# Rework of the helper that isolates loop-valued semaphore waits on the SP and Pool queues of the expert stage

A Trainium2 kernel in raw Bass, reviewed for correctness before it was run.

## The reference

~~~python
import math
import jax, jax.numpy as jnp
from jax import lax
import numpy as np
D_MODEL = 1024
BATCH = 1
SEQ = 1024
DEPTH = 1
DEC_BATCH = 1
DEC_SEQ = 64
PAST_LEN = 2048
CHUNK = 64
Q_BLOCK = 128
EPS = 1e-6
NEG_INF = -1e30
SSM_WIDTH = D_MODEL // 2
SSM_GROUP = 16
SSM_GROUPS = SSM_WIDTH // SSM_GROUP
SSM_STATE = 64
DT_MIN = 0.001
DT_MAX = 0.1
N_HEADS = 8
HEAD_DIM = 64
ATTN_WIDTH = N_HEADS * HEAD_DIM
IDX_HEADS = 8
IDX_DIM = 32
IDX_WEIGHT_SCALE = (IDX_HEADS * IDX_DIM) ** -0.5
TOPK_MAX = 256
N_GROUPS = 4
EXPERTS_PER_GROUP = 4
N_EXPERTS = N_GROUPS * EXPERTS_PER_GROUP
EXPERT_DIM = 256
TOP_K_IN_GROUP = 2
IN_SPLITS = (SSM_WIDTH, ATTN_WIDTH, HEAD_DIM, HEAD_DIM, IDX_HEADS * IDX_DIM, IDX_DIM, IDX_HEADS, D_MODEL, D_MODEL)
IN_WIDTH = sum(IN_SPLITS)
IN_OFFSETS = tuple(int(o) for o in np.cumsum(IN_SPLITS)[:-1])
kernel_name = 'chunk_causal_s5_dsa_hmoe_step'
def rms_norm(x, gain=None):
    x32 = x.astype(jnp.float32)
    y = x32 * lax.rsqrt(jnp.mean(x32 * x32, axis=-1, keepdims=True) + EPS)
    if gain is not None:
        y = y * gain.astype(jnp.float32)
    return y.astype(x.dtype)
def _complex_affine_combine(e1, e2):
    a1r, a1i, b1r, b1i = e1
    a2r, a2i, b2r, b2i = e2
    return (a1r * a2r - a1i * a2i,
            a1r * a2i + a1i * a2r,
            a2r * b1r - a2i * b1i + b2r,
            a2r * b1i + a2i * b1r + b2i)
def s5_scan(u, a_re, a_im, log_dt, b_re, b_im, c_re, c_im, d_skip, h0_re, h0_im):
    bsz, t_len, _ = u.shape
    f32 = jnp.float32
    ug = u.astype(f32).reshape(bsz, t_len, SSM_GROUPS, SSM_GROUP)
    ar = a_re.astype(f32)
    ai = a_im.astype(f32)
    dt = jnp.exp(log_dt.astype(f32))[:, None]
    decay = jnp.exp(ar * dt)
    lam_re = decay * jnp.cos(ai * dt)
    lam_im = decay * jnp.sin(ai * dt)
    den = ar * ar + ai * ai
    num_re = lam_re - 1.0
    coef_re = (num_re * ar + lam_im * ai) / den
    coef_im = (lam_im * ar - num_re * ai) / den
    br = b_re.astype(f32)
    bi = b_im.astype(f32)
    bb_re = coef_re[..., None] * br - coef_im[..., None] * bi
    bb_im = coef_re[..., None] * bi + coef_im[..., None] * br
    x_re = jnp.einsum('gpj,btgj->btgp', bb_re, ug)
    x_im = jnp.einsum('gpj,btgj->btgp', bb_im, ug)
    if h0_re is not None:
        hr0 = h0_re.astype(f32)
        hi0 = h0_im.astype(f32)
        x_re = x_re.at[:, 0].add(lam_re * hr0 - lam_im * hi0)
        x_im = x_im.at[:, 0].add(lam_re * hi0 + lam_im * hr0)
    lr = jnp.broadcast_to(lam_re, x_re.shape)
    li = jnp.broadcast_to(lam_im, x_im.shape)
    _, _, h_re, h_im = lax.associative_scan(_complex_affine_combine, (lr, li, x_re, x_im), axis=1)
    y = (jnp.einsum('gjp,btgp->btgj', c_re.astype(f32), h_re)
         - jnp.einsum('gjp,btgp->btgj', c_im.astype(f32), h_im)
         + d_skip.astype(f32).reshape(SSM_GROUPS, SSM_GROUP) * ug)
    return y.reshape(bsz, t_len, SSM_WIDTH).astype(u.dtype), h_re[:, -1], h_im[:, -1]
def dsa_block(q, qi, wi, q_pos, k, v, ki, k_pos, top_k):
    f32 = jnp.float32
    idx_dot = jnp.einsum('bthi,bsi->bths', qi, ki)
    score = jnp.einsum('bth,bths->bts', wi.astype(f32), jax.nn.relu(idx_dot).astype(f32))
    q_chunk = q_pos // CHUNK
    admissible = (k_pos[None, :] // CHUNK) <= q_chunk[:, None]
    score = jnp.where(admissible[None], score, NEG_INF)
    _, sel = lax.top_k(score, top_k)
    gather = jax.vmap(lambda rows, ids: rows[ids])
    k_sel = gather(k, sel)
    v_sel = gather(v, sel)
    valid = (k_pos[sel] // CHUNK) <= q_chunk[None, :, None]
    logits = jnp.einsum('bthd,btjd->bthj', q, k_sel).astype(f32) * HEAD_DIM ** -0.5
    logits = jnp.where(valid[:, :, None, :], logits, NEG_INF)
    probs = jax.nn.softmax(logits, axis=-1).astype(v.dtype)
    return jnp.einsum('bthj,btjd->bthd', probs, v_sel)
def dsa_prompt(q, k, v, qi, ki, wi):
    bsz, seq_len = k.shape[0], k.shape[1]
    top_k = min(TOPK_MAX, seq_len // 4)
    pos = jnp.arange(seq_len, dtype=jnp.int32)
    n_blk = seq_len // Q_BLOCK
    def to_blocks(t):
        return jnp.swapaxes(t.reshape((bsz, n_blk, Q_BLOCK) + t.shape[2:]), 0, 1)
    def body(args):
        qb, qib, wib, pb = args
        return dsa_block(qb, qib, wib, pb, k, v, ki, pos, top_k)
    out = lax.map(body, (to_blocks(q), to_blocks(qi), to_blocks(wi), pos.reshape(n_blk, Q_BLOCK)))
    return jnp.swapaxes(out, 0, 1).reshape(bsz, seq_len, N_HEADS, HEAD_DIM)
def dsa_step(q, k, v, qi, ki, wi, past_k, past_v, past_ki):
    past_len = past_k.shape[1]
    t_len = q.shape[1]
    k_all = jnp.concatenate([past_k, k], axis=1)
    v_all = jnp.concatenate([past_v, v], axis=1)
    ki_all = jnp.concatenate([past_ki, ki], axis=1)
    total = past_len + t_len
    top_k = min(TOPK_MAX, total // 4)
    k_pos = jnp.arange(total, dtype=jnp.int32)
    q_pos = past_len + jnp.arange(t_len, dtype=jnp.int32)
    return dsa_block(q, qi, wi, q_pos, k_all, v_all, ki_all, k_pos, top_k)
def hier_moe(h, w_rg, b_rg, w_re, b_re, w_gate, w_up, w_down):
    shp = h.shape
    f32 = jnp.float32
    t = h.reshape(-1, D_MODEL)
    g_logits = (t @ w_rg + b_rg).astype(f32)
    g_prob = jax.nn.softmax(g_logits, axis=-1)
    g_idx = jnp.argmax(g_logits, axis=-1)
    g_w = jnp.take_along_axis(g_prob, g_idx[:, None], axis=-1)
    e_logits = (t @ w_re + b_re).astype(f32).reshape(-1, N_GROUPS, EXPERTS_PER_GROUP)
    e_in = jnp.take_along_axis(e_logits, g_idx[:, None, None], axis=1)[:, 0]
    top_v, top_i = lax.top_k(e_in, TOP_K_IN_GROUP)
    top_w = jax.nn.softmax(top_v, axis=-1) * g_w
    eid = g_idx[:, None] * EXPERTS_PER_GROUP + top_i
    combine = jnp.sum(jax.nn.one_hot(eid, N_EXPERTS, dtype=f32) * top_w[..., None], axis=1)
    hid = jax.nn.silu(jnp.einsum('nd,edf->nef', t, w_gate)) * jnp.einsum('nd,edf->nef', t, w_up)
    out = jnp.einsum('nef,efd->nd', hid * combine[..., None].astype(hid.dtype), w_down)
    return out.reshape(shp)
def hybrid_layer(x, c, lw, past):
    (w_ada, b_ada, w_in, a_re, a_im, log_dt, sb_re, sb_im, sc_re, sc_im, d_skip, w_glu,
     q_gain, k_gain, kidx_gain, w_attn_out, w_out,
     w_rg, b_rg, w_re, b_re, w_gate, w_up, w_down) = lw
    bsz, t_len, _ = x.shape
    mod = jax.nn.silu(c) @ w_ada + b_ada
    sh1, sc1, g1, sh2, sc2, g2 = jnp.split(mod[:, None, :], 6, axis=-1)
    h = rms_norm(x) * (1.0 + sc1) + sh1
    proj = h @ w_in
    u, q, k, v, qi, ki, wi, gate_a, gate_b = jnp.split(proj, IN_OFFSETS, axis=-1)
    q = rms_norm(q.reshape(bsz, t_len, N_HEADS, HEAD_DIM), q_gain)
    k = rms_norm(k, k_gain)
    qi = qi.reshape(bsz, t_len, IDX_HEADS, IDX_DIM)
    ki = rms_norm(ki, kidx_gain)
    wi = wi * IDX_WEIGHT_SCALE
    if past is None:
        y_ssm, s_re, s_im = s5_scan(u, a_re, a_im, log_dt, sb_re, sb_im, sc_re, sc_im, d_skip, None, None)
        attn = dsa_prompt(q, k, v, qi, ki, wi)
    else:
        past_k, past_v, past_ki, h0_re, h0_im = past
        y_ssm, s_re, s_im = s5_scan(u, a_re, a_im, log_dt, sb_re, sb_im, sc_re, sc_im, d_skip, h0_re, h0_im)
        attn = dsa_step(q, k, v, qi, ki, wi, past_k, past_v, past_ki)
    z = jax.nn.gelu(y_ssm)
    glu_val, glu_gate = jnp.split(z @ w_glu, 2, axis=-1)
    out_a = glu_val * jax.nn.sigmoid(glu_gate)
    out_b = attn.reshape(bsz, t_len, ATTN_WIDTH) @ w_attn_out
    merged = jax.nn.sigmoid(gate_a) * out_a + jax.nn.sigmoid(gate_b) * out_b
    x = x + g1 * (merged @ w_out)
    h2 = rms_norm(x) * (1.0 + sc2) + sh2
    x = x + g2 * hier_moe(h2, w_rg, b_rg, w_re, b_re, w_gate, w_up, w_down)
    return x, k, v, ki, s_re, s_im
def setup_inputs(seed: int = 0) -> dict:
    key = jax.random.key(seed)
    ks = jax.random.split(key, 40)
    f32 = jnp.float32
    def nrm(i, shape, scale):
        return jax.random.normal(ks[i], shape, f32) * scale
    G, P, J = SSM_GROUPS, SSM_STATE, SSM_GROUP
    return {
        'x_prompt': nrm(0, (BATCH, SEQ, D_MODEL), 1.0),
        'x_sample': nrm(1, (DEC_BATCH, DEC_SEQ, D_MODEL), 1.0),
        'cache_k': nrm(2, (DEPTH, DEC_BATCH, PAST_LEN, HEAD_DIM), 1.0),
        'cache_v': nrm(3, (DEPTH, DEC_BATCH, PAST_LEN, HEAD_DIM), 1.0),
        'cache_kidx': nrm(4, (DEPTH, DEC_BATCH, PAST_LEN, IDX_DIM), 1.0),
        'state_ssm_re': nrm(5, (DEPTH, DEC_BATCH, G, P), 0.3),
        'state_ssm_im': nrm(6, (DEPTH, DEC_BATCH, G, P), 0.3),
        'c_prompt': nrm(7, (BATCH, D_MODEL), 1.0),
        'c_sample': nrm(8, (DEC_BATCH, D_MODEL), 1.0),
        'w_ada': nrm(9, (DEPTH, D_MODEL, 6 * D_MODEL), D_MODEL ** -0.5),
        'b_ada': nrm(10, (DEPTH, 6 * D_MODEL), 0.02),
        'w_in': nrm(11, (DEPTH, D_MODEL, IN_WIDTH), D_MODEL ** -0.5),
        'ssm_a_re': -0.5 + nrm(12, (DEPTH, G, P), 0.01),
        'ssm_a_im': jnp.pi * jnp.arange(P, dtype=f32) + nrm(13, (DEPTH, G, P), 0.01),
        'ssm_log_dt': jax.random.uniform(ks[14], (DEPTH, G), f32, math.log(DT_MIN), math.log(DT_MAX)),
        'ssm_b_re': nrm(15, (DEPTH, G, P, J), (2 * J) ** -0.5),
        'ssm_b_im': nrm(16, (DEPTH, G, P, J), (2 * J) ** -0.5),
        'ssm_c_re': nrm(17, (DEPTH, G, J, P), P ** -0.5),
        'ssm_c_im': nrm(18, (DEPTH, G, J, P), P ** -0.5),
        'ssm_d': nrm(19, (DEPTH, SSM_WIDTH), 0.5),
        'w_glu': nrm(20, (DEPTH, SSM_WIDTH, 2 * D_MODEL), SSM_WIDTH ** -0.5),
        'q_gain': 1.0 + nrm(21, (DEPTH, HEAD_DIM), 0.02),
        'k_gain': 1.0 + nrm(22, (DEPTH, HEAD_DIM), 0.02),
        'kidx_gain': 1.0 + nrm(23, (DEPTH, IDX_DIM), 0.02),
        'w_attn_out': nrm(24, (DEPTH, ATTN_WIDTH, D_MODEL), ATTN_WIDTH ** -0.5),
        'w_out': nrm(25, (DEPTH, D_MODEL, D_MODEL), D_MODEL ** -0.5),
        'w_route_group': nrm(26, (DEPTH, D_MODEL, N_GROUPS), D_MODEL ** -0.5),
        'b_route_group': nrm(27, (DEPTH, N_GROUPS), 0.01),
        'w_route_expert': nrm(28, (DEPTH, D_MODEL, N_EXPERTS), D_MODEL ** -0.5),
        'b_route_expert': nrm(29, (DEPTH, N_EXPERTS), 0.01),
        'w_gate': nrm(30, (DEPTH, N_EXPERTS, D_MODEL, EXPERT_DIM), D_MODEL ** -0.5),
        'w_up': nrm(31, (DEPTH, N_EXPERTS, D_MODEL, EXPERT_DIM), D_MODEL ** -0.5),
        'w_down': nrm(32, (DEPTH, N_EXPERTS, EXPERT_DIM, D_MODEL), EXPERT_DIM ** -0.5),
    }
def reference(x_prompt, x_sample, cache_k, cache_v, cache_kidx, state_ssm_re, state_ssm_im,
              c_prompt, c_sample, w_ada, b_ada, w_in, ssm_a_re, ssm_a_im, ssm_log_dt,
              ssm_b_re, ssm_b_im, ssm_c_re, ssm_c_im, ssm_d, w_glu, q_gain, k_gain, kidx_gain,
              w_attn_out, w_out, w_route_group, b_route_group, w_route_expert, b_route_expert,
              w_gate, w_up, w_down):
    xp = x_prompt
    xs = x_sample
    kp_l, vp_l, kip_l, srp_l, sip_l = [], [], [], [], []
    ks_l, vs_l, kis_l, srs_l, sis_l = [], [], [], [], []
    for l in range(DEPTH):
        lw = (w_ada[l], b_ada[l], w_in[l], ssm_a_re[l], ssm_a_im[l], ssm_log_dt[l],
              ssm_b_re[l], ssm_b_im[l], ssm_c_re[l], ssm_c_im[l], ssm_d[l], w_glu[l],
              q_gain[l], k_gain[l], kidx_gain[l], w_attn_out[l], w_out[l],
              w_route_group[l], b_route_group[l], w_route_expert[l], b_route_expert[l],
              w_gate[l], w_up[l], w_down[l])
        xp, kp, vp, kip, srp, sip = hybrid_layer(xp, c_prompt, lw, None)
        past = (cache_k[l], cache_v[l], cache_kidx[l], state_ssm_re[l], state_ssm_im[l])
        xs, kss, vss, kiss, srs, sis = hybrid_layer(xs, c_sample, lw, past)
        kp_l.append(kp); vp_l.append(vp); kip_l.append(kip); srp_l.append(srp); sip_l.append(sip)
        ks_l.append(kss); vs_l.append(vss); kis_l.append(kiss); srs_l.append(srs); sis_l.append(sis)
    return (xp, xs,
            jnp.stack(kp_l), jnp.stack(vp_l), jnp.stack(kip_l), jnp.stack(srp_l), jnp.stack(sip_l),
            jnp.stack(ks_l), jnp.stack(vs_l), jnp.stack(kis_l), jnp.stack(srs_l), jnp.stack(sis_l))
_drawn_inputs = setup_inputs
def setup_inputs(seed=0):
    import zlib
    import numpy as np
    out = dict(_drawn_inputs(seed))
    spreads = {}
    factors = {'ssm_a_re': 13.387,
     'q_gain': 8.0,
     'k_gain': 3.439,
     'kidx_gain': 3.335,
     'b_route_expert': 8.0,
     'b_route_group': 2.967}
    for name, (base, spread) in spreads.items():
        noise = np.random.default_rng([zlib.crc32(name.encode()), seed]).standard_normal(out[name].shape)
        drawn = base * np.exp(spread * noise) if base else spread * noise
        out[name] = __import__('jax').numpy.asarray(drawn.astype(out[name].dtype))
    for name, factor in factors.items():
        out[name] = (out[name] * factor).astype(out[name].dtype)
    return out
~~~

## The kernel before

This version passed the check below.

Parts that the change does not touch are left out, as marked.

~~~python
import math
from contextlib import ExitStack
import concourse.bass as bass
from concourse import mybir
F32 = mybir.dt.float32
BF16 = mybir.dt.bfloat16
I32 = mybir.dt.int32
U32 = mybir.dt.uint32
ALU = mybir.AluOpType
ACT = mybir.ActivationFunctionType
AX = mybir.AxisListType
P = 128
D = 1024
KD = D // P
SEQ, DEC = 1024, 64
NT = SEQ + DEC
PT = SEQ // P
TILES = PT + 1
PAST = 2048
CB = PAST // P
NS = PAST + DEC
EPS = 1e-6
NEG = -1e30
H, HD = 8, 64
IH, ID = 8, 32
TOPK = 256
G, ST, J = 32, 64, 16
PAIR = G // 2
T = 8
NCH = SEQ // T
SCH = DEC // T
COLS = NCH + 1 + SCH + 1
S0 = NCH + 1
NG, EPG, NE, FD = 4, 4, 16, 256
SLOTS = 256
MAXT = (2 * NT + NE * (SLOTS - 1)) // SLOTS
MAXT += MAXT % 2
OFF_U, OFF_Q, OFF_R, OFF_GA, OFF_GB = 0, 512, 1024, 1448, 2472
RW = OFF_GA - OFF_R
TW = 512 + RW
K0, V0, QI0, KI0, WI0 = 512, 576, 640, 896, 928
def rows_of(t):
    return P if t < PT else DEC
class Chain:
    def __init__(self, engine, sem):
        self.engine, self.sem, self.n = engine, sem, 0
    def __call__(self, instruction):
        instruction.then_inc(self.sem, 1)
        self.n += 1
        self.engine.wait_ge(self.sem, self.n)
class Mem:
    pass
def constants(nc, m, A):
    made = m.sem("constants_made")
    with nc.Block() as block:
        @block.gpsimd
        def _(pool):
            step = Chain(pool, made)
            step(nc.gpsimd.memset(m.ident[:, :], 0.0))
            step(nc.gpsimd.affine_select(out=m.ident[:, :], in_=m.ident[:, :], compare_op=ALU.not_equal,
                                         fill=1.0, base=0, pattern=[[-1, P]], channel_multiplier=1))
            nc.gpsimd.memset(m.ones[:, :], 1.0)
            step(nc.gpsimd.memset(m.tri[:, :], 1.0))
            step(nc.gpsimd.affine_select(out=m.tri[:, :], in_=m.tri[:, :], compare_op=ALU.is_gt,
                                         fill=0.0, base=0, pattern=[[1, P]], channel_multiplier=-1))
def adaln(nc, m, A, first, last, tag):
    with ExitStack() as ctx:
        n = last - first
        NB = 3
        w = ctx.enter_context(nc.sbuf_tensor("wada" + tag, [P, NB, KD, 512], F32))
        b = ctx.enter_context(nc.sbuf_tensor("bada" + tag, [1, n * 512], F32))
        row = m.modrow
        stored = m.sem("ada_row_stored" + tag)
        c16 = ctx.enter_context(nc.sbuf_tensor("c16" + tag, [2 * KD, P], F32))
# ... lines 75 to 134 left out
def norm_in(nc, m, A):
    with ExitStack() as ctx:
        NB = 3
        x = ctx.enter_context(nc.sbuf_tensor("n1_x", [P, NB, D], F32))
        xn = ctx.enter_context(nc.sbuf_tensor("n1_xn", [P, 2, D], F32))
        junk = ctx.enter_context(nc.sbuf_tensor("n1_sq", [P, D], F32))
        st = ctx.enter_context(nc.sbuf_tensor("n1_st", [P, TILES, 4], F32))
# ... lines 142 to 144 left out
        with nc.Block() as block:
            @block.sync
            def _(sp):
                for t in range(TILES):
                    r = rows_of(t)
                    if t >= NB:
                        sp.wait_ge(xnr, t - NB + 1)
                    src = A.x_prompt[0, t * P:(t + 1) * P, :] if t < PT else A.x_sample[0, :, :]
                    sp.dma_start(x[0:r, t % NB, :], src).then_inc(x_in[t % NB], 16)
            @block.scalar
# ... lines 155 to 202 left out
def project(nc, m, A, O):
    with ExitStack() as ctx:
        sb = lambda name, shape: ctx.enter_context(nc.sbuf_tensor(name, shape, F32))
# ... lines 206 to 224 left out
        with nc.Block() as block:
            @block.sync
            def _(sp):
# ... lines 228 to 233 left out
                for t in range(TILES):
                    r = rows_of(t)
                    sl = slice(t * P, t * P + r)
                    vo = O.v_prompt[0, 0, sl, :] if t < PT else O.v_sample[0, 0, :, :]
                    ko = O.k_prompt[0, 0, sl, :] if t < PT else O.k_sample[0, 0, :, :]
                    kio = O.kidx_prompt[0, 0, sl, :] if t < PT else O.kidx_sample[0, 0, :, :]
                    sp.wait_ge(tokr, t + 1)
                    sp.dma_start(vo, tok[0:r, t % 2, V0:V0 + HD]).then_inc(vst[t % 2], 16)
# ... lines 242 to 252 left out
            def _(pe):
                def transposes(t):
# ... lines 255 to 258 left out
                    for j in range(8):
                        src = (qn[0:r, t % 2, j * P:(j + 1) * P] if j < 4 else
                               m.tokqi[0:r, t % 2, (j - 4) * P:(j - 3) * P] if j < 6 else
                               (kk, ki4)[j - 6][0:r, t % 2, :, :].rearrange("p a d -> p (a d)"))
                        i = nc.tensor.transpose(m.ps[:, 6 + j // 4, (j % 4) * P:(j % 4) * P + r], src, m.ident[0:r, 0:r])
# ... lines 264 to 268 left out
                for t in range(TILES):
# ... lines 270 to 281 left out
                    for k in range(KD):
                        lhs = m.hT[:, k, t:SEQ:T] if t < T else m.hT[:, k, SEQ:NT]
                        i = nc.tensor.matmul(m.ps[0:r, 4 + t % 2, :], lhs, w[:, k, 0:512], start=k == 0, stop=k == KD - 1)
                    i.then_inc(up, 1)
# ... lines 286 to 289 left out
            def _(act):
# ... lines 291 to 293 left out
                for t in range(TILES):
# ... lines 295 to 313 left out
                    if t < T:
                        i = nc.scalar.copy(m.u[:, :, t, :], src.rearrange("c (g j) -> c g j", j=J))
                    else:
                        i = nc.scalar.copy(m.us[:, :], src)
                    i.then_inc(ue, 1)
            @block.vector
            def _(dve):
# ... lines 321 to 333 left out
                for t in range(TILES):
# ... lines 335 to 356 left out
                    nc.vector.tensor_scalar(m.wi[0:r, t, :], row[:, WI0:WI0 + IH], (IH * ID) ** -0.5, None, ALU.mult)
                    vd = m.v[:, t, :] if t < PT else m.vs[0:DEC, CB, :]
                    nc.vector.tensor_copy(vd, row[:, V0:V0 + HD]).then_inc(nr, 1)
                    if t:
                        evacuate(t - 1)
                evacuate(PT)
def cache_keys(nc, m, A):
    with ExitStack() as ctx:
        sb = lambda name, shape: ctx.enter_context(nc.sbuf_tensor(name, shape, F32))
# ... lines 366 to 398 left out
TWO_PI_HI = 6.28125
TWO_PI_MID = 0.0019350051879882812
TWO_PI_LO = 2 * math.pi - TWO_PI_HI - TWO_PI_MID
ROUND = 1.5 * 2.0 ** 23
PI_BELOW = 3.1415925
# ... lines 404 to 416 left out
def ssm_parameters(nc, m, A):
    with ExitStack() as ctx:
        sb = lambda name, shape: ctx.enter_context(nc.sbuf_tensor(name, shape, F32))
# ... lines 420 to 427 left out
        pw = sb("sp_powers", [P, 2, PAIR, T + 1])
        idle = m.zT[:, :, :].rearrange("p a n -> p (a n)")
        wt = idle[:, 0:2 * PAIR * P].rearrange("p (c q t j) -> p c q t j", c=2, q=PAIR, t=T)
        tmp = sb("sp_tmp", [P, PAIR * NCH // 2])
        ksb = idle[0:J, 0:G * P].rearrange("j (g n) -> j g n", g=G)
        dd = m.tokqi[0:J, :, :].rearrange("j a n -> j (a n)").rearrange("j (g i) -> j g i", g=G)
        ld, lc = m.sem("sp_loaded"), m.sem("sp_c_loaded")
# ... lines 435 to 441 left out
        with nc.Block() as block:
            @block.sync
            def _(sp):
# ... lines 445 to 461 left out
                sp.wait_ge(mst, 16 * T)
            @block.gpsimd
            def _(pool):
                nc.gpsimd.memset(m.M[:, :, :], 0.0).then_inc(mz, 1)
            @block.tensor
            def _(pe):
# ... lines 468 to 600 left out
def ssm_scan(nc, m, A, O):
    GQ, PQ = G // 4, PAIR // 4
    with ExitStack() as ctx:
        sb = lambda name, shape: ctx.enter_context(nc.sbuf_tensor(name, shape, F32))
# ... lines 605 to 742 left out
SEL = range(2, PT)
SC_COL = {t: P * sum(j + 1 for j in range(2, t)) for t in SEL}
SC_SAMPLE = P * sum(j + 1 for j in SEL)
SC_W = SC_SAMPLE + PAST + DEC
MK_COL = {t: P * sum(j + 1 for j in range(t)) for t in range(PT)}
MK_SAMPLE = P * sum(j + 1 for j in range(PT))
MK_W = MK_SAMPLE + PAST + DEC
def keys_of(t):
    return (P * (t + 1), MK_COL[t]) if t < PT else (PAST + DEC, MK_SAMPLE)
def pieces(n, size=1024):
    return [(k, min(size, n - k)) for k in range(0, n, size)]
def index_scores(nc, m):
    units = [(t, k, w) for t in SEL for k, w in pieces(P * (t + 1))] + [(PT, k, w) for k, w in pieces(PAST + DEC)]
    with ExitStack() as ctx:
        relu = ctx.enter_context(nc.sbuf_tensor("ix_relu", [P, 4, 1024], F32))
        ps, free, rl, acc, chain = (m.sem("ix_" + n) for n in ("psum", "psum_free", "relu", "added", "dve_chain"))
        with nc.Block() as block:
            @block.tensor
            def _(pe):
                n = 0
                for t, k0, w in units:
                    r = rows_of(t)
                    src = m.kiT if t < PT else m.kiTs
                    for h in range(IH):
                        q = slice(ID * (h % 4), ID * (h % 4 + 1))
# ... lines 768 to 787 left out
            def _(dve):
                step = Chain(dve, chain)
                n = 0
                for t, k0, w in units:
                    r = rows_of(t)
                    c = (SC_COL[t] if t < PT else SC_SAMPLE) + k0
                    sc = m.sc[0:r, c:c + w]
                    for h in range(IH):
                        dve.wait_ge(rl, n + 1)
                        wt = m.wi[0:r, t, h:h + 1]
                        if h == 0:
                            i = nc.vector.tensor_scalar(sc, relu[0:r, n % 4, 0:w], wt, None, ALU.mult)
                        else:
                            i = nc.vector.scalar_tensor_tensor(sc, relu[0:r, n % 4, 0:w], wt, sc, ALU.mult, ALU.add)
                        i.then_inc(acc, 1)
# ... lines 803 to 806 left out
def select_keys(nc, m):
    NL = len(SEL) + 1
    lists = [(P, SC_COL[t], P * (t + 1), MK_COL[t]) for t in SEL] + [(DEC, SC_SAMPLE, PAST + DEC, MK_SAMPLE)]
    with ExitStack() as ctx:
        sb = lambda name, shape, dt=F32: ctx.enter_context(nc.sbuf_tensor(name, shape, dt))
# ... lines 812 to 822 left out
        with nc.Block() as block:
            @block.vector
            def _(dve):
# ... lines 826 to 838 left out
                STEPS = NL + 4
# ... lines 840 to 864 left out
                for t in range(2):
                    c = MK_COL[t] + P * (t + 1)
                    i = v.memset(m.mask[0:DEC, c - DEC:c], NEG)
                    if t:
                        i.then_inc(done, 1)
                    else:
                        step(i)
            @block.sync
# ... lines 873 to 876 left out
def attention(nc, m):
    units = [(t, h) for t in range(PT) for h in range(H)] + [(PT, h) for h in range(H // 2)]
    NU = len(units)
# ... lines 880 to 884 left out
    SCALE = HD ** -0.5
    with ExitStack() as ctx:
        sb = lambda name, shape, dt=F32: ctx.enter_context(nc.sbuf_tensor(name, shape, dt))
# ... lines 888 to 899 left out
        with nc.Block() as block:
            @block.tensor
            def _(pe):
                def scores(u):
                    t, h = units[u]
                    r = rows_of(t)
                    for c, (k0, w) in enumerate(chunks[u]):
# ... lines 907 to 909 left out
                        for b, (k, x) in enumerate(pieces(w, 512)):
                            out = m.ps[:, 2 * (n % 2) + b, 0:x]
                            if t < PT:
                                half = slice(HD * (h % 2), HD * (h % 2 + 1))
                                i = nc.tensor.matmul(out, m.qT[half, h // 2, t * P:(t + 1) * P],
                                                     m.kT[half, k0 + k:k0 + k + x], start=True, stop=True)
                            else:
                                i = nc.tensor.matmul(out, qb[:, h, :], m.kTs[:, k0 + k:k0 + k + x], start=True, stop=True)
                        i.then_inc(sp_, 1)
# ... lines 919 to 927 left out
                def values(u):
                    t, h = units[u]
                    pe.wait_ge(te, g_at[u + 1])
                    if h == 0 and t:
                        pe.wait_ge(oc, t)
                    src = m.v if t < PT else m.vs
                    for b, (k, x) in enumerate(blocks[u]):
                        i = nc.tensor.matmul(m.ps[:, 6, h * HD:(h + 1) * HD], pT[0:x, u % 2, b, :], src[0:x, b, :],
# ... lines 936 to 961 left out
            def _(dve):
                v = nc.vector
                def normalise(t):
                    first = t * H
                    n = H if t < PT else H // 2
                    dve.wait_ge(pv, first + n)
                    v.reciprocal(rs[:, first:first + n], sm[:, first:first + n]).then_inc(rr, 1)
                    dve.wait_ge(rr, t + 1)
                    if t >= 2:
                        dve.wait_ge(otp, t - 1)
                    dst = o[:, t % 2, :].rearrange("p (h d) -> p h d", d=HD) if t < PT else os_[:, :, :]
                    v.tensor_tensor(dst, m.ps[:, 6, 0:n * HD].rearrange("p (h d) -> p h d", d=HD),
                                    bc(rs[:, first:first + n], 2, HD), ALU.mult).then_inc(oc, 1)
# ... lines 975 to 1007 left out
            def _(act):
                def copies(u):
                    for g, bs in enumerate(groups[u]):
# ... lines 1011 to 1015 left out
                        if x == P:
                            i = nc.scalar.copy(pT[:, u % 2, 4 * g:4 * g + len(bs), :].rearrange("p b n -> p (b n)"),
                                               m.ps[:, 4 + n % 2, 0:len(bs) * P])
                        else:
                            i = nc.scalar.copy(pT[0:x, u % 2, 4 * g, :], m.ps[0:x, 4 + n % 2, 0:P])
                        i.then_inc(te, 1)
# ... lines 1022 to 1043 left out
SPANS = ((0, 512), (512, 512), (1024, DEC))
def merge(nc, m, A):
    GB, AT, GA, GG, GV = range(5)
    NB = 3
    units = [(c, lo, n) for c in range(KD) for lo, n in SPANS]
    with ExitStack() as ctx:
        sb = lambda name, shape: ctx.enter_context(nc.sbuf_tensor(name, shape, F32))
# ... lines 1051 to 1060 left out
        with nc.Block() as block:
# ... lines 1062 to 1069 left out
            def _(pe):
                for u, (c, lo, n) in enumerate(units):
                    if u % 3 == 0:
                        pe.wait_ge(wl[c % NB], 80 * (c // NB + 1))
                    for j, at, nk, _, _, rhs in parts:
                        seq = 5 * u + j
                        if seq >= 8:
                            pu, pj = divmod(seq - 8, 5)
                            if pj in (AT, GV):
                                pe.wait_ge(dv, 4 * pu + (1 if pj == AT else 2))
                            else:
                                pe.wait_ge(sgr, 3 * pu + {GB: 1, GA: 2, GG: 3}[pj])
                        for k in range(nk):
# ... lines 1083 to 1117 left out
def output_projection(nc, m, A):
    with ExitStack() as ctx:
        sb = lambda name, shape: ctx.enter_context(nc.sbuf_tensor(name, shape, F32))
# ... lines 1121 to 1135 left out
        with nc.Block() as block:
            @block.sync
            def _(sp):
# ... lines 1139 to 1143 left out
                for t in range(TILES + 1):
                    if t < TILES:
                        r = rows_of(t)
                        if t >= 2:
                            sp.wait_ge(pa, t - 1)
                        src = A.x_prompt[0, t * P:(t + 1) * P, :] if t < PT else A.x_sample[0, :, :]
                        sp.dma_start(x[0:r, t % 2, :], src).then_inc(xl[t % 2], 16)
                    if t:
# ... lines 1152 to 1161 left out
            def _(pe):
# ... lines 1163 to 1190 left out
                for t in range(TILES + 2):
# ... lines 1192 to 1195 left out
                    if t >= 2:
                        route(t - 2)
            @block.gpsimd
            def _(pool):
                for t in range(TILES):
                    r = rows_of(t)
                    pool.wait_ge(dm, t + 1)
                    pool.wait_ge(xl[t % 2], 16 * (t // 2 + 1))
                    nc.gpsimd.tensor_tensor(xa[0:r, t % 2, :], xa[0:r, t % 2, :], x[0:r, t % 2, :], ALU.add).then_inc(pa, 1)
                    pool.wait_ge(hm, t + 1)
                    nc.gpsimd.tensor_tensor(h2[0:r, t % 2, :], h2[0:r, t % 2, :], sh2[0:r, int(t == PT), :],
                                            ALU.add).then_inc(hr, 1)
            @block.scalar
# ... lines 1209 to 1259 left out
def routing(nc, m, A):
    LT = MAXT + 3
    with ExitStack() as ctx:
        sb = lambda name, shape, dt=F32: ctx.enter_context(nc.sbuf_tensor(name, shape, dt))
# ... lines 1264 to 1273 left out
        iota = sb("rt_iota", [P, LT], I32)
        spare = sb("rt_spare", [MAXT * 2, P], I32)
        rows = sb("rt_rows", [MAXT * 2, P], I32)
        rowsf = sb("rt_rowsf", [MAXT * 2, P])
        tok = sb("rt_tok", [P, 2, TILES], I32)
        ids = sb("rt_ids", [P, 3, MAXT * 2])
        bl, io, chain, ex1, ex2, ea, mr, pp, zs, sr, sct, rl, rf, rp = (m.sem("rt_" + n) for n in (
            "bias_loaded", "iotas", "dve_chain", "exp_group", "exp_expert", "exps", "choices_ready", "psum",
# ... lines 1282 to 1285 left out
        with nc.Block() as block:
            @block.sync
            def _(sp):
# ... lines 1289 to 1293 left out
                sp.dma_start(rows[:, :], m.tok_dram.rearrange("(a p) o -> a (p o)", p=P)).then_inc(rl, 16)
            @block.gpsimd
            def _(pool):
                nc.gpsimd.iota(iota[:, :], [[1, LT]], base=0, channel_multiplier=0).then_inc(io, 1)
                nc.gpsimd.iota(tok[:, :, :], [[NT, 2], [P, TILES]], base=0, channel_multiplier=1).then_inc(io, 1)
                nc.gpsimd.iota(spare[:, :], [[1, P]], base=2 * NT, channel_multiplier=P).then_inc(io, 1)
                pool.wait_ge(io, 3)
                pool.wait_ge(zs, 16)
                pool.wait_ge(sr, 1)
                for t in range(TILES):
                    r = rows_of(t)
                    for c in range(2):
                        nc.gpsimd.indirect_dma_start(
                            out=m.tok_dram, out_offset=bass.IndirectOffsetOnAxis(ap=m.slot[0:r, c, t:t + 1], axis=0),
                            in_=tok[0:r, c, t:t + 1], in_offset=None).then_inc(sct, 16)
# ... lines 1309 to 1315 left out
            def _(pe):
# ... lines 1317 to 1320 left out
                pe.wait_ge(rf, 1)
                nc.tensor.transpose(m.ps[:, 2, 0:MAXT * 2], rowsf[:, :], m.ident[0:MAXT * 2, 0:MAXT * 2]).then_inc(rp, 1)
            @block.vector
            def _(dve):
                v = nc.vector
                step = Chain(dve, chain)
                tt, ts = v.tensor_tensor, v.tensor_scalar
                def first_of_highest(values, highest, oh):
                    step(v.tensor_reduce(highest, values, AX.X, ALU.max))
                    step(tt(oh, values, bc(highest, 2, 4), ALU.is_equal))
                    step(ts(free, oh[:, :, 0], -1.0, 1.0, ALU.mult, ALU.add))
                    for j in range(1, 4):
                        step(tt(oh[:, :, j], oh[:, :, j], free, ALU.mult))
                        step(tt(free, free, oh[:, :, j], ALU.subtract))
                lg = m.logits
                dve.wait_ge(bl, 32)
                step(tt(lg[:, :, :], lg[:, :, :], bc(bias[:, :], 1, TILES), ALU.add))
                groups = lg[:, :, 0:NG]
                first_of_highest(groups, gm, ohg)
                tt(gl, groups, bc(gm, 2, 4), ALU.subtract).then_inc(ex1, 1)
                prod = s16[:, 0]
                step(tt(prod, lg[:, :, NG:].rearrange("p t (g j) -> p t g j", g=NG), bc(ohg, 3, EPG), ALU.mult))
                step(v.tensor_reduce(e2, prod.rearrange("p t g j -> p t j g"), AX.X, ALU.add))
                first_of_highest(e2, v1, oh1)
                step(v.scalar_tensor_tensor(e2, oh1, NEG, e2, ALU.mult, ALU.add))
                first_of_highest(e2, v2, oh2)
                tt(dd, v2, v1, ALU.subtract).then_inc(ex2, 1)
                dve.wait_ge(ea, 2)
                step(v.tensor_reduce(gs, e1, AX.X, ALU.add))
                step(ts(den, aa, 1.0, None, ALU.add))
                step(tt(den, den, gs, ALU.mult))
                step(v.reciprocal(m.wt[:, 0, :], den))
                step(tt(m.wt[:, 1, :], m.wt[:, 0, :], aa, ALU.mult))
                for c, oh in enumerate((oh1, oh2)):
                    step(tt(s16[:, c], bc(ohg, 3, EPG), bc(oh, 2, NG), ALU.mult))
                    step(v.memset(s16[DEC:P, c, PT, :, :], 0.0))
                tt(s16[:, 2], s16[:, 0], s16[:, 1], ALU.add).then_inc(mr, 1)
                dve.wait_ge(pp, 1)
                fl = lambda a: a.rearrange("p t g j -> p (t g j)")
                step(v.tensor_copy(tot[:, :, :].rearrange("p t e -> p (t e)"), m.ps[:, 1, 0:TILES * NE]))
                step(v.memset(base[:, 0, :], 0.0))
                for t in range(TILES):
                    step(tt(base[:, t + 1, :], base[:, t, :], tot[:, t, :], ALU.add))
                count, tiles, done, start = (ex[:, j, :] for j in range(4))
                step(ts(tiles, base[:, TILES, :], 0.0, None, ALU.is_gt))
                for j in range(1, -(-NT // SLOTS)):
                    step(v.scalar_tensor_tensor(tiles, base[:, TILES, :], float(j * SLOTS), tiles, ALU.is_gt, ALU.add))
                step(v.tensor_tensor_scan(done, m.ones[:, 0:NE], tiles, 0.0, ALU.mult, ALU.add))
                step(tt(start, done, tiles, ALU.subtract))
                step(ts(start, start, float(SLOTS), None, ALU.mult))
                step(tt(tot[:, :, :], base[:, 0:TILES, :], bc(start, 1, TILES), ALU.add))
                step(tt(tot[:, :, :].rearrange("p t e -> p (t e)"), tot[:, :, :].rearrange("p t e -> p (t e)"),
                        m.ps[:, 0, 0:TILES * NE], ALU.add))
                for c in range(2):
                    step(tt(s16[:, c].rearrange("p t g j -> p t (g j)"), s16[:, c].rearrange("p t g j -> p t (g j)"),
                            tot[:, :, :], ALU.mult))
                    step(v.tensor_reduce(s1[:, 10 + c, :], s16[:, c].rearrange("p t g j -> p t (g j)"), AX.X, ALU.add))
                v.tensor_copy(m.slot[:, :, :], s1[:, 10:12, :]).then_inc(sr, 1)
                dve.wait_ge(io, 3)
                step(v.tensor_copy(ti[:, :], iota[:, :]))
                step(tt(cmp[:, :, :], bc(ti[:, :], 2, NE), bc(done, 1, LT), ALU.is_ge))
                step(v.tensor_reduce(te[:, 0, :], cmp[:, :, :], AX.X, ALU.add))
                step(ts(m.tile_expert[:, :], te[:, 0, :], float(NE - 1), None, ALU.min))
                step(ts(te[:, 1, 0:1], done[:, NE - 1:NE], 0.5, -0.25, ALU.mult, ALU.add))
                step(ts(te[:, 1, 0:1], te[:, 1, 0:1], ROUND, None, ALU.add))
                step(ts(te[:, 1, 0:1], te[:, 1, 0:1], -ROUND, None, ALU.add))
                step(tt(te[:, 1, 1:2], te[:, 1, 0:1], te[:, 1, 0:1], ALU.add))
                step(tt(te[:, 1, 1:2], te[:, 1, 1:2], done[:, NE - 1:NE], ALU.is_lt))
                step(tt(m.pairs[:, :], te[:, 1, 0:1], te[:, 1, 1:2], ALU.add))
                dve.wait_ge(rl, 16)
                v.tensor_copy(rowsf[:, :], rows[:, :]).then_inc(rf, 1)
                dve.wait_ge(rp, 1)
                step(v.tensor_copy(ids[:, 0, :], m.ps[:, 2, 0:MAXT * 2]))
                step(v.tensor_copy(m.slot_row[:, 0:MAXT * 2], ids[:, 0, :]))
                step(ts(ids[:, 1, :], ids[:, 0, :], NT - 0.5, -float(NT), ALU.is_ge, ALU.mult))
                step(tt(ids[:, 1, :], ids[:, 1, :], ids[:, 0, :], ALU.add))
                step(ts(ids[:, 2, :], ids[:, 1, :], NT - 0.5, None, ALU.is_lt))
                step(v.memset(m.slot_token[:, :], 0))
                step(tt(m.slot_token[:, 0:MAXT * 2], ids[:, 1, :], ids[:, 2, :], ALU.mult))
def experts(nc, m, A):
    with ExitStack() as ctx:
        sb = lambda name, shape, dt=F32: ctx.enter_context(nc.sbuf_tensor(name, shape, dt))
        wg = sb("ex_wg", [P, 2, KD, FD])
        wu = sb("ex_wu", [P, 2, KD, FD])
        wd = sb("ex_wd", [P, 2, 2, D])
        idx = sb("ex_idx", [P, 2, 2], I32)
        row = sb("ex_row", [P, 2, 2], I32)
        xg = sb("ex_x", [P, 2, 2, D])
        xT = sb("ex_xT", [P, 2, KD, SLOTS])
        sl = sb("ex_silu", [P, 2, SLOTS])
        hid = sb("ex_hid", [P, 2, 2, SLOTS])
        yo = sb("ex_y", [P, 2, 2, D])
        wl, gl, ys = ([m.sem(f"ex_{n}{i}") for i in range(2)] for n in ("w_loaded", "x_gathered", "y_stored"))
        ic, rc, tp, xed, xea, gp, slr, hr, dn, yea, yed = (m.sem("ex_" + n) for n in (
            "index_copied", "row_copied", "x_transposed", "xT_by_dve", "xT_by_act", "gate_up_psum", "silu_ready", "hid_ready",
            "down_psum", "y_by_act", "y_by_dve"))
        begun = m.sem("ex_begun")
        def wait(engine, sem, value):
            if not (isinstance(value, int) and value <= 0):
                engine.wait_ge(sem, value)
        def wait_alone(engine, sem, value):
            engine.wait_ge(begun, 1)
            engine.wait_ge(sem, value)
        def run(engine, body, before=None, after=None):
            pairs = engine.value_load(m.pairs[0:1, 0:1], min_val=2, max_val=MAXT // 2)
            if before:
                before()
            body(0)
            with engine.Fori(1, pairs) as i:
                body(i)
            if after:
                after(pairs)
        with nc.Block() as block:
            @block.sync
            def _(sp):
                def weights(i, b):
                    e = sp.value_load(m.tile_expert[0:1, bass.ds(2 * i + b, 1)], min_val=0, max_val=NE - 1)
                    for dst, src in ((wg, A.w_gate), (wu, A.w_up), (wd, A.w_down)):
                        sp.dma_start(dst[:, b, :, :], src[bass.ds(e, 1), :, :].rearrange("o (k p) n -> p (o k) n", p=P)) \
                            .then_inc(wl[b], 16)
                def body(i):
                    for b in range(2):
                        wait_alone(sp, dn, 4 * (2 * i + b) + 4)
                        weights(i + 1, b)
                def after(pairs):
                    for b in range(2):
                        wait_alone(sp, wl[b], 48 * pairs + 48)
                run(sp, body, lambda: (weights(0, 0), weights(0, 1)), after)
            @block.gpsimd
            def _(pool):
                def gather(i, b):
                    n = 2 * i + b
                    wait(pool, tp, 4 * n - 4)
                    nc.gpsimd.tensor_copy(idx[:, b, :], m.slot_token[:, bass.ds(2 * n, 2)]).then_inc(ic, 1)
                    wait_alone(pool, ic, n + 1)
                    for a in range(2):
                        nc.gpsimd.indirect_dma_start(
                            out=xg[:, b, a, :], out_offset=None, in_=m.h2_dram,
                            in_offset=bass.IndirectOffsetOnAxis(ap=idx[:, b, a:a + 1], axis=0)).then_inc(gl[b], 16)
                def scatter(i, b):
                    n = 2 * i + b
                    wait(pool, ys[b], 32 * i)
                    nc.gpsimd.tensor_copy(row[:, b, :], m.slot_row[:, bass.ds(2 * n, 2)]).then_inc(rc, 1)
                    pool.wait_ge(rc, n + 1)
                    for a, ready in enumerate((yea, yed)):
                        wait_alone(pool, ready, 2 * n + 2)
                        nc.gpsimd.indirect_dma_start(
                            out=m.y_dram, out_offset=bass.IndirectOffsetOnAxis(ap=row[:, b, a:a + 1], axis=0),
                            in_=yo[:, b, a, :], in_offset=None).then_inc(ys[b], 16)
                def body(i):
                    gather(i, 1)
                    scatter(i, 0)
                    gather(i + 1, 0)
                    scatter(i, 1)
                def after(pairs):
                    wait_alone(pool, ys[0], 32 * pairs)
                    wait_alone(pool, ys[1], 32 * pairs)
                run(pool, body, lambda: gather(0, 0), after)
            @block.tensor
            def _(pe):
                def transposes(i, b):
                    n = 2 * i + b
                    pe.wait_ge(gl[b], 32 * i + 32)
                    for q in range(4):
                        wait(pe, (xed, xea)[q % 2], 2 * n + q // 2)
                        for k in range(2):
                            for a in range(2):
                                j = nc.tensor.transpose(m.ps[:, q % 2, SLOTS * k + P * a:SLOTS * k + P * (a + 1)],
                                                        xg[:, b, a, P * (2 * q + k):P * (2 * q + k + 1)], m.ident[:, :])
                        j.then_inc(tp, 1)
                def gate_up(i, b):
                    n = 2 * i + b
                    pe.wait_ge(wl[b], 48 * i + 48)
                    pe.wait_ge(xed, 2 * n + 2)
                    pe.wait_ge(xea, 2 * n + 2)
                    for f in range(2):
                        wait(pe, hr, 2 * n - 1 + f)
                        for x, w in enumerate((wg, wu)):
                            for k in range(KD):
                                j = nc.tensor.matmul(m.ps[:, 2 + f, SLOTS * x:SLOTS * (x + 1)],
                                                     w[:, b, k, P * f:P * (f + 1)], xT[:, b, k, :],
                                                     start=k == 0, stop=k == KD - 1)
                        j.then_inc(gp, 1)
                def down(i, b):
                    n = 2 * i + b
                    pe.wait_ge(hr, 2 * n + 2)
                    for a in range(2):
                        wait(pe, (yea, yed)[a], 2 * n)
                        for c in range(2):
                            for f in range(2):
                                j = nc.tensor.matmul(m.ps[:, 4 + 2 * a + c, :], hid[:, b, f, P * a:P * (a + 1)],
                                                     wd[:, b, f, 512 * c:512 * (c + 1)], start=f == 0, stop=f == 1)
                            j.then_inc(dn, 1)
                def body(i):
# ... lines 1515 to 1522 left out
            def _(act):
# ... lines 1524 to 1527 left out
                def half(i, b):
# ... lines 1529 to 1535 left out
                    for c in range(2):
                        act.wait_ge(dn, 4 * n + c + 1)
                        nc.scalar.copy(yo[:, b, 0, 512 * c:512 * (c + 1)], m.ps[:, 4 + c, :]).then_inc(yea, 1)
                act.wait_ge(begun, 1)
                run(act, lambda i: (half(i, 0), half(i, 1)), lambda: xts(0, 0))
            @block.vector
            def _(dve):
# ... lines 1543 to 1547 left out
                def half(i, b):
# ... lines 1549 to 1554 left out
                    for c in range(2):
                        dve.wait_ge(dn, 4 * n + c + 3)
                        v.tensor_copy(yo[:, b, 1, 512 * c:512 * (c + 1)], m.ps[:, 6 + c, :]).then_inc(yed, 1)
                v.memset(sl[:, :, :], 0.0).then_inc(begun, 1)
                dve.wait_ge(begun, 1)
                run(dve, lambda i: (half(i, 0), half(i, 1)), lambda: xts(0, 0))
def combine(nc, m, A, O):
    with ExitStack() as ctx:
        sb = lambda name, shape: ctx.enter_context(nc.sbuf_tensor(name, shape, F32))
        NB = 2
# ... lines 1565 to 1569 left out
        with nc.Block() as block:
# ... lines 1571 to 1586 left out
            def _(sp):
                for t in range(TILES + 1):
# ... lines 1589 to 1595 left out
                    if t:
                        u = t - 1
                        sp.wait_ge(orr, u + 1)
                        dst = O.y_prompt[0, u * P:(u + 1) * P, :] if u < PT else O.y_sample[0, :, :]
                        sp.dma_start(dst, o[0:rows_of(u), u % NB, :]).then_inc(os_[u % NB], 16)
                for i in range(NB):
# ... lines 1602 to 1606 left out
def new_semaphore(nc, m, name):
    m.sems.append(nc.alloc_semaphore(name))
    return m.sems[-1]
def program(nc, A, O, stop=99):
# ... lines 1611 to 1613 left out
    m.sem = lambda name: new_semaphore(nc, m, name)
    with ctx:
        def sb(name, shape, dt=F32):
            return ctx.enter_context(nc.sbuf_tensor(name, shape, dt))
        m.ps = ctx.enter_context(nc.psum_tensor("ps", [P, 8, 512], F32))
# ... lines 1619 to 1622 left out
        m.mod_dram = nc.dram_tensor("mod", [2, 6 * D], F32, kind="Internal").ap()
# ... lines 1624 to 1627 left out
        with nc.sbuf_tensor("modrow", [2, 2 * D], F32) as m.modrow:
# ... lines 1629 to 1632 left out
        m.q_dram = nc.dram_tensor("q_dram", [P, 4, NT], F32, kind="Internal").ap()
# ... lines 1634 to 1641 left out
        m.x1_dram = nc.dram_tensor("x1_dram", [NT, D], F32, kind="Internal").ap()
        m.h2_dram = nc.dram_tensor("h2_dram", [NT, D], F32, kind="Internal").ap()
        m.y_dram = nc.dram_tensor("y_dram", [2 * NT + MAXT * SLOTS, D], F32, kind="Internal").ap()
        m.tok_dram = nc.dram_tensor("tok_dram", [MAXT * SLOTS, 1], I32, kind="Internal").ap()
        m.us_dram = nc.dram_tensor("us_dram", [DEC, 512], F32, kind="Internal").ap()
        with nc.sbuf_tensor("u", [P, G, T, J], F32) as m.u, nc.sbuf_tensor("us", [DEC, 512], F32) as m.us:
            with nc.sbuf_tensor("qT", [P, 4, NT], F32) as m.qT:
                project(nc, m, A, O)
            if stop <= 2: return
            with ExitStack() as ssm:
                ssb = lambda name, shape: ssm.enter_context(nc.sbuf_tensor(name, shape, F32))
# ... lines 1653 to 1664 left out
        with ExitStack() as at:
            asb = lambda name, shape, dt=F32: at.enter_context(nc.sbuf_tensor(name, shape, dt))
            m.mask = asb("mask", [P, MK_W], BF16)
            m.kTs = asb("kTs", [P, PAST + DEC])
            with nc.sbuf_tensor("kiTs", [P, PAST + DEC], F32) as m.kiTs, nc.sbuf_tensor("sc", [P, SC_W], F32) as m.sc:
# ... lines 1670 to 1677 left out
        with nc.sbuf_tensor("modrow2", [2, 4 * D], F32) as m.modrow:
            adaln(nc, m, A, 4, 12, "b")
        m.logits = sb("logits", [P, TILES, NG + NE])
        with nc.sbuf_tensor("mergedT", [P, KD, NT], F32) as m.mergedT:
# ... lines 1682 to 1693 left out
        m.slot = sb("slot", [P, 2, TILES], I32)
        m.slot_row = sb("slot_row", [P, MAXT * 2], I32)
        m.slot_token = sb("slot_token", [P, MAXT * 2 + 4], I32)
        m.tile_expert = sb("tile_expert", [P, MAXT + 3], I32)
        m.pairs = sb("pairs", [P, 1], I32)
        routing(nc, m, A)
        if stop <= 8: return
        experts(nc, m, A)
        combine(nc, m, A, O)
_INS = ['x_prompt', 'x_sample', 'cache_k', 'cache_v', 'cache_kidx', 'state_ssm_re', 'state_ssm_im',
# ... lines 1704 to 1707 left out
_LAYERED = {n for n in _INS if n.startswith(('w_', 'cache', 'state', 'ssm'))}
_OUTS = [('y_prompt', (1, SEQ, D)), ('y_sample', (1, DEC, D)),
# ... lines 1710 to 1715 left out
STOP = 99
def kernel(**inputs):
# ... lines 1718 to 1722 left out
    for name in _INS:
        a = _np.ascontiguousarray(inputs[name])
        arrays[f"in_{name}"] = a
        ap = nc.dram_tensor(f"in_{name}", a.shape, F32, kind="ExternalInput").ap()
        vars(ins)[name] = ap[0] if name in _LAYERED else ap
    for name, shape in _OUTS:
        vars(outs)[name] = nc.dram_tensor(f"out_{name}", shape, F32, kind="ExternalOutput").ap()
# ... lines 1730 to 1733 left out
~~~

## The change

The expert loop waits on semaphores whose targets depend on the loop register, and on SP and Pool these waits must not be tied to the DMA that follows. Instead of pairing each one with an already satisfied wait on `begun`, the helper now issues the real wait and then a small carrier instruction. On Pool the carrier is a one-element memset of `idle`, and on other engines it is a reload of `m.pairs`. DMA order and semaphore targets stay as they were.

~~~diff
--- before.py
+++ after.py
@@ -1413,15 +1413,19 @@
         wl, gl, ys = ([m.sem(f"ex_{n}{i}") for i in range(2)] for n in ("w_loaded", "x_gathered", "y_stored"))
         ic, rc, tp, xed, xea, gp, slr, hr, dn, yea, yed = (m.sem("ex_" + n) for n in (
             "index_copied", "row_copied", "x_transposed", "xT_by_dve", "xT_by_act", "gate_up_psum", "silu_ready", "hid_ready",
             "down_psum", "y_by_act", "y_by_dve"))
+        idle = sb("ex_idle", [1, 1])
         begun = m.sem("ex_begun")
         def wait(engine, sem, value):
             if not (isinstance(value, int) and value <= 0):
                 engine.wait_ge(sem, value)
         def wait_alone(engine, sem, value):
-            engine.wait_ge(begun, 1)
             engine.wait_ge(sem, value)
+            if engine is nc.gpsimd:
+                engine.memset(idle[:, :], 0)
+            else:
+                engine.value_load(m.pairs[0:1, 0:1], min_val=2, max_val=MAXT // 2)
         def run(engine, body, before=None, after=None):
             pairs = engine.value_load(m.pairs[0:1, 0:1], min_val=2, max_val=MAXT // 2)
             if before:
                 before()
~~~

## The check

The check is the build for the chip, then a run in the instruction-level simulator with its race detector on. The run must end, and the outputs must be finite and agree with the reference within bounds. The ways it can end:

A. it passes
B. a data race: two accesses to the same memory (SBUF, PSUM or DRAM) that nothing orders, a PSUM bank conflict among them
C. a semaphore race: a wait that different increments can meet, or an increment or clear that is not ordered with a wait and can change what the wait sees
D. deadlock or hang: instructions wait on each other for ever, whether the build finds the cycle, the simulator stops, or the run times out
E. NaN or inf turns up in an output or on the way
F. wrong values: finite, but they differ from the reference by more than the check allows
G. a read of memory that was never written or still holds another tile's data, or an access out of bounds
H. the build refuses the kernel: no space, an operand or instruction that the hardware rules do not allow, or a check of the builder such as low-precision accumulation
I. the chip stops the program with an error

## The review, before the run

Only `wait_alone` changes, plus a 4-byte buffer `idle`. It is called by SP (before `weights`, and in `after`) and by Pool (before the indirect DMAs, and in `after`).

**Counts, with MAXT = 24 and pairs P ≤ 12.**
- `dn` gets 4 per tile from `down`. SP waits for `4 * (2 * i + b) + 4`, at most 8P, which equals the total.
- `wl[b]` gets 48 in the prologue and 48 per trip, so 48P + 48 matches `after`.
- `ic` rises once per gather, in the order n = 0, 1, 2, …, so `n + 1` names that gather's copy.
- `rc` rises once per scatter in the same order.
- `yea` and `yed` get 2 per tile against `2 * n + 2`.
- `ys[b]` gets 32 per trip against `32 * pairs`.
- No target moved and no new cycle appears, because the carriers wait on nothing else.

**Dropping `begun` on SP and Pool.** It ordered them behind `v.memset(sl[:, :, :], 0.0)`. Neither queue touches `sl`. ACT, which writes it, still has `act.wait_ge(begun, 1)`, and DVE keeps its own wait. Safe.

**Does the wait still protect the DMA?** In `gather`, the DMA reads `idx` after the `ic` wait, which is now followed by `engine.memset(idle[:, :], 0)`. If that wait rides on the memset, the later DMA in the same Pool stream must be held behind it. The indirect DMA is issued in program order on the Pool queue, so an in-order stream inherits the wait. The second DMA of each scatter already relied on such inheritance from `pool.wait_ge(rc, n + 1)`. Probably safe, though it depends on Pool's wait blocking its whole stream.

**`idle` itself.** It is never read. Its only conflict is write-after-write between successive Pool memsets. In `scatter` the a = 0 and a = 1 memsets have one DMA between them and no increment on the first. The wait on `yed` comes from DVE and does not descend from the first memset. Both writes are on one engine, on the same partition and hence the same Q7 core. The Trainium skill's GPSIMD page limits its unordered case to a Pool instruction that reads partitions a different core wrote, so this pair lies outside it. A detector that demands a semaphore for every same-engine overlap would still report it. This is the place that deserves the least trust.

**`value_load` on SP.** It reads `m.pairs`, written by DVE in `routing`, a block that has closed, and SP already performs the same load in `run`. The new point is a loop-valued wait directly in front of a `value_load` of `m.pairs`. Immediate waits already sit there on ACT and DVE. Multiple register-valued waits before one instruction already build in `gate_up`. A refusal to place a register wait on this load is possible but no line shows one.

**Registers.** SP goes from 7 `value_load` results (1 in `run`, 2 in the prologue, 4 in the two emitted bodies) to 13. If `engine is nc.gpsimd` were false, Pool would take the load path instead: 15 extra loads, still meaningful code.

**Space.** The large `ex_` tensors take about 102 KiB per partition, so a [1, 1] fp32 tensor is negligible. Its name is new.

**Bounds.** `slot_token` has 52 columns against a largest use of 50. `tile_expert` has 27 columns against a largest index of 25. Both are unchanged.

**Numerics.** No value that reaches an output is touched. `idle` is fp32 and set to 0, and nothing consumes the loaded pair count from the helper.

The two open doubts are the unchained memsets of `idle` and the loop-valued wait on SP's load. Neither has a line proving failure, and the dependencies that carry data still hold.

A 0.43, B 0.33, C 0.03, D 0.04, E 0.01, F 0.02, G 0.01, H 0.12, I 0.01

Forecast: A.

## The result

The version failed with a data race.

~~~text
RaceCondition: Single-core race (core 0)
WRITE(ex_idle) without proper synchronization with prior op WRITE(ex_idle) which is Pool instruction #61, but this WRITE is only synchronized with Pool instructions through #60.
Prior Instruction I-8368 :  PL Memset wait:S[ex_y_by_act]>=2 out=[dt.float32@ex_idle_set:[[1, 1], [1, 1]]] mode=Const constant=0 
Current Instruction I-8373 :  PL Memset wait:S[ex_y_by_dve]>=2 out=[dt.float32@ex_idle_set:[[1, 1], [1, 1]]] mode=Const constant=0 
~~~

## The repair

A later version passed the same check. Against the failing version:

~~~diff
--- before.py
+++ after.py
@@ -1408,29 +1408,26 @@
         xg = sb("ex_x", [P, 2, 2, D])
         xT = sb("ex_xT", [P, 2, KD, SLOTS])
         sl = sb("ex_silu", [P, 2, SLOTS])
         hid = sb("ex_hid", [P, 2, 2, SLOTS])
         yo = sb("ex_y", [P, 2, 2, D])
         wl, gl, ys = ([m.sem(f"ex_{n}{i}") for i in range(2)] for n in ("w_loaded", "x_gathered", "y_stored"))
         ic, rc, tp, xed, xea, gp, slr, hr, dn, yea, yed = (m.sem("ex_" + n) for n in (
             "index_copied", "row_copied", "x_transposed", "xT_by_dve", "xT_by_act", "gate_up_psum", "silu_ready", "hid_ready",
             "down_psum", "y_by_act", "y_by_dve"))
-        idle = sb("ex_idle", [1, 1])
-        begun = m.sem("ex_begun")
+        idle = sb("ex_idle", [1, 7])
+        begun, idle_set = m.sem("ex_begun"), m.sem("ex_idle_set")
         def wait(engine, sem, value):
             if not (isinstance(value, int) and value <= 0):
                 engine.wait_ge(sem, value)
-        def wait_alone(engine, sem, value):
-            engine.wait_ge(sem, value)
-            if engine is nc.gpsimd:
-                engine.memset(idle[:, :], 0)
-            else:
-                engine.value_load(m.pairs[0:1, 0:1], min_val=2, max_val=MAXT // 2)
+        def wait_alone(place, sem, value):
+            nc.gpsimd.wait_ge(sem, value)
+            nc.gpsimd.tensor_tensor(idle[:, place:place + 1], idle[:, 0:1], idle[:, 0:1], ALU.add)
         def run(engine, body, before=None, after=None):
             pairs = engine.value_load(m.pairs[0:1, 0:1], min_val=2, max_val=MAXT // 2)
             if before:
                 before()
             body(0)
             with engine.Fori(1, pairs) as i:
                 body(i)
             if after:
                 after(pairs)
@@ -1438,53 +1435,53 @@
             @block.sync
             def _(sp):
                 def weights(i, b):
                     e = sp.value_load(m.tile_expert[0:1, bass.ds(2 * i + b, 1)], min_val=0, max_val=NE - 1)
                     for dst, src in ((wg, A.w_gate), (wu, A.w_up), (wd, A.w_down)):
                         sp.dma_start(dst[:, b, :, :], src[bass.ds(e, 1), :, :].rearrange("o (k p) n -> p (o k) n", p=P)) \
                             .then_inc(wl[b], 16)
                 def body(i):
                     for b in range(2):
-                        wait_alone(sp, dn, 4 * (2 * i + b) + 4)
+                        sp.wait_ge(dn, 4 * (2 * i + b) + 4)
                         weights(i + 1, b)
-                def after(pairs):
-                    for b in range(2):
-                        wait_alone(sp, wl[b], 48 * pairs + 48)
-                run(sp, body, lambda: (weights(0, 0), weights(0, 1)), after)
+                run(sp, body, lambda: (weights(0, 0), weights(0, 1)))
             @block.gpsimd
             def _(pool):
                 def gather(i, b):
                     n = 2 * i + b
                     wait(pool, tp, 4 * n - 4)
                     nc.gpsimd.tensor_copy(idx[:, b, :], m.slot_token[:, bass.ds(2 * n, 2)]).then_inc(ic, 1)
-                    wait_alone(pool, ic, n + 1)
+                    wait_alone(1 + b, ic, n + 1)
                     for a in range(2):
                         nc.gpsimd.indirect_dma_start(
                             out=xg[:, b, a, :], out_offset=None, in_=m.h2_dram,
                             in_offset=bass.IndirectOffsetOnAxis(ap=idx[:, b, a:a + 1], axis=0)).then_inc(gl[b], 16)
                 def scatter(i, b):
                     n = 2 * i + b
                     wait(pool, ys[b], 32 * i)
                     nc.gpsimd.tensor_copy(row[:, b, :], m.slot_row[:, bass.ds(2 * n, 2)]).then_inc(rc, 1)
                     pool.wait_ge(rc, n + 1)
                     for a, ready in enumerate((yea, yed)):
-                        wait_alone(pool, ready, 2 * n + 2)
+                        wait_alone(3 + 2 * b + a, ready, 2 * n + 2)
                         nc.gpsimd.indirect_dma_start(
                             out=m.y_dram, out_offset=bass.IndirectOffsetOnAxis(ap=row[:, b, a:a + 1], axis=0),
                             in_=yo[:, b, a, :], in_offset=None).then_inc(ys[b], 16)
                 def body(i):
                     gather(i, 1)
                     scatter(i, 0)
                     gather(i + 1, 0)
                     scatter(i, 1)
                 def after(pairs):
-                    wait_alone(pool, ys[0], 32 * pairs)
-                    wait_alone(pool, ys[1], 32 * pairs)
+                    for b in range(2):
+                        pool.wait_ge(ys[b], 32 * pairs)
+                        pool.wait_ge(wl[b], 48 * pairs + 48)
+                nc.gpsimd.memset(idle[:, 0:1], 0.0).then_inc(idle_set, 1)
+                pool.wait_ge(idle_set, 1)
                 run(pool, body, lambda: gather(0, 0), after)
             @block.tensor
             def _(pe):
                 def transposes(i, b):
                     n = 2 * i + b
                     pe.wait_ge(gl[b], 32 * i + 32)
                     for q in range(4):
                         wait(pe, (xed, xea)[q % 2], 2 * n + q // 2)
                         for k in range(2):
~~~

## Which parts matter

Each of these was run through the same check:

- only the part of the repair at lines 1417 to 1418 (from `idle = sb("ex_idle", [1, 1])`) of the failing version: failed with a data race, as before
- only the part of the repair at lines 1447 to 1452 (from `wait_alone(sp, dn, 4 * (2 * i + b) + 4)`) of the failing version: failed with a data race, as before

## Why

**The fault.** The helper's carrier on Pool writes one shared element with no semaphore of its own:

`engine.memset(idle[:, :], 0)`

In `scatter` the helper runs twice in a row, from `for a, ready in enumerate((yea, yed)):`. Nothing between the two calls waits on the first memset.

**Which pair the tool names.** The waits are `S[ex_y_by_act]>=2` and `S[ex_y_by_dve]>=2`. The target is `2 * n + 2`, so n = 0. That is `scatter(0, 0)`, inside `body(0)`, which runs ahead of the `Fori`. Pool's order there is:

1. `nc.gpsimd.tensor_copy(row[:, b, :], ...).then_inc(rc, 1)`
2. `pool.wait_ge(rc, n + 1)`
3. wait on `yea`, first memset of `idle` (Pool #61)
4. indirect DMA for a = 0
5. wait on `yed`, second memset of `idle`

The `rc` wait proves the row copy complete, and with it the Pool compute before it. The `yea` and `yed` increments come from ACT and DVE and do not depend on the first memset. So the second memset is covered only up to the work before #61, which matches "only synchronized with Pool instructions through #60". That #60 is the row copy fits this order, but the message does not print it.

**Why earlier memsets were not reported.** `gather(0, 0)` and `gather(0, 1)` each write `idle` too. The first of them has no earlier memset. The second has in front of it a wait on `ic`, raised by an index copy that Pool issues after the first memset. The first memset of `scatter(0, 0)` likewise has the `rc` wait in front of it. The a = 0 / a = 1 pair is the first without such a link.

By the same reading the pattern recurs in every `scatter`. It recurs again in `after`, where the `ys[0]` memset has no link to the last scatter memset, nor the `ys[1]` memset to the `ys[0]` one. The message names one pair, so these others are a reading of the code, not something a run showed.

**What the repair does.** The new carrier is `nc.gpsimd.tensor_tensor(idle[:, place:place + 1], idle[:, 0:1], idle[:, 0:1], ALU.add)`. The places are `1 + b` for gathers and `3 + 2 * b + a` for scatters: columns 1 to 6, one for each use in a trip. Consecutive carriers now write different bytes. A column is written again at the next use of its place (the next trip, or for column 1 also `body(0)` after the first `gather(0, 0)`), and an `ic` or `rc` wait on a later Pool copy stands between. In `after`, plain `pool.wait_ge` replaces the carriers. Column 0 is only read after `pool.wait_ge(idle_set, 1)`, which follows its single memset. The unordered overlap is removed, not hidden.

**What the part runs decide.** Widening `idle` to `[1, 7]` and adding `idle_set` alone failed as before, because the memset of `idle[:, :]` still covers every column. The SP hunk alone also failed as before. SP never writes `idle`, so dropping its `value_load` carriers does not touch the race. The repair needs that hunk at least because its new helper no longer takes an engine and is tied to Pool. Neither part is enough alone. By reading, the race is removed by the new `wait_alone` body, its `place` arguments and the new `after`, together with the wider `idle` that they need.

**Not settled.** No run shows whether `tensor_tensor` was needed, or whether a memset of `idle[:, place:place + 1]`, with plain waits in `after`, would pass (not run). Nothing shows why the final `wl` waits moved to Pool.

## On a chip

Probably no harm: both memsets store 0 and no instruction reads `idle`, so either order leaves the same bytes; this rests on the code. The Trainium skill's "GPSIMD Engine Reference" says one Pool instruction does not hold back the next, but its hazard is a read of partitions that a different core wrote, and no such read of `idle` exists here. No chip run is shown.

## The review in hindsight

The review found the exact pair and then forecast A, with 0.33 on B. It wrote: "the a = 0 and a = 1 memsets have one DMA between them and no increment on the first", and added that "A detector that demands a semaphore for every same-engine overlap would still report it".

The step that went wrong is weighing this by hardware: "so this pair lies outside it". A rule about reads across Q7 cores says nothing of what the race detector demands, and the check runs that detector. The closing "Neither has a line proving failure" treated the missing ordering as an open doubt, although the review had just shown that no semaphore ordered the two writes.

The passing code already showed the practice. `Chain` adds `then_inc` and a `wait_ge` on the same engine after each step, and `constants` uses it on Pool between a memset and an `affine_select` of the same tile. `attention` waits on `rr` between two DVE instructions. In these places same-engine program order was not being relied on for overlapping accesses.

For unordered memsets the review named only the pair in `scatter`. The two carriers in Pool's `after` write the same element with no link either. Its semaphore counts and its doubts about SP's `value_load` were not what failed.

## What to carry to other kernels

When an instruction is added only to carry a wait, treat its output as a real write. Two such writes to the same bytes, even constant ones on one engine that nobody reads, were reported as a race when no semaphore proved the first complete. For each pair of carriers that write the same bytes, look between them for a wait on the completion of the first, or of a compute instruction that the same engine issued after it, or for an explicit drain. If there is none, separate bytes for each call site are one repair to consider, and the next write of those bytes on a later loop trip needs the same check. A plain wait writes nothing, but check which instruction it will then be tied to. Enlarging the scratch tensor alone does nothing while every carrier still writes all of it.
